# A change to a kernel

A Trainium2 kernel in Tile. Each change is traced through the code before it is run; then its result is given, and at the end why.

## The inputs

From the reference program:

~~~python
D_MODEL = 1024
BATCH = 1
SEQ = 256
DEPTH = 2
N_MIXERS = 2
N_HEADS = 8
HEAD_DIM = D_MODEL // N_HEADS
DIFF_HALF = HEAD_DIM // 2
MOBA_BLOCK = 256
MOBA_TOPK = 3
Q_BLOCK = 128
D_FF = -(-8 * D_MODEL // (3 * 256)) * 256
N_BUCKETS = 32
MAX_EXACT = N_BUCKETS // 2
MAX_DISTANCE = 2048
N_MOBA_LAYERS = (DEPTH + 1) // 2
N_DIFF_LAYERS = DEPTH // 2
RMS_EPS = 1e-6
NEG_INF = -1e30
DEPTH_2 = 1
N_MIXERS_2 = 3
CONF_CONV_WIDTH = 31
POOL_WINDOWS = (2, 4, 8, 16)
POOL_GROUPS = len(POOL_WINDOWS)
POOL_GROUP_DIM = D_MODEL // POOL_GROUPS
SHORT_CONV_WIDTH = 3
FFN_CONV_WIDTH = 3
D_FF_2 = 2816
LN_EPS = 1e-5
N_A = (DEPTH_2 + N_MIXERS_2 - 1) // N_MIXERS_2
N_B = (DEPTH_2 + N_MIXERS_2 - 2) // N_MIXERS_2
N_C = (DEPTH_2 + N_MIXERS_2 - 3) // N_MIXERS_2
_drawn_inputs = setup_inputs
def setup_inputs(seed=0):
    out = dict(first_inputs(seed))
    for name, value in second_inputs(seed + 1).items():
        if name != "x":
            out[name + "_2"] = value
    return out
def setup_inputs(seed=0):
    import zlib
    import numpy as np
    out = dict(_drawn_inputs(seed))
    spreads = {}
    factors = {'mod_b_2': 2.814,
     'norm_pre_mix_2': 5.671,
     'norm_post_mix_2': 6.04,
     'norm_pre_ffn_2': 4.676,
     'norm_post_ffn_2': 6.213,
     'a_pw1_b_2': 8.0,
     'a_dw_b_2': 7.641,
     'a_ln_g_2': 5.156,
     'a_ln_b_2': 8.0,
     'a_pw2_b_2': 8.0,
     'f_dw_b_2': 8.0}
    for name, (base, spread) in spreads.items():
        noise = np.random.default_rng([zlib.crc32(name.encode()), seed]).standard_normal(out[name].shape)
        drawn = base * np.exp(spread * noise) if base else spread * noise
        out[name] = __import__('jax').numpy.asarray(drawn.astype(out[name].dtype))
    for name, factor in factors.items():
        out[name] = (out[name] * factor).astype(out[name].dtype)
    return out
~~~

## The kernel

This version passes the check below.

~~~python
import math
from contextlib import ExitStack
import numpy as np
import concourse.bass as bass
import concourse.tile as tile
from concourse import mybir
from concourse.masks import make_identity
from concourse._compat import with_exitstack
F32 = mybir.dt.float32
F32R = mybir.dt.float32r
AF = mybir.ActivationFunctionType
ALU = mybir.AluOpType
PSUM = bass.MemoryType.PSUM
DRAM = bass.MemoryType.DRAM
P = 128
S = 256
D = 1024
NH = 8
DH = 128
FF = 2816
NK = D // P
EPS = 1e-6
LN_EPS = 1e-5
CW = 31
N_BUCKETS = 32
MAX_DISTANCE = 2048
BIG = 1e30
DVE_TILES = 2
PE_TILES = tuple(range(DVE_TILES, D // P))
UW = S + CW
def bucket_rows():
    exact = N_BUCKETS // 2
    rel = np.maximum(255 - np.arange(384), 0)
    nf = np.maximum(rel, 1).astype(np.float32)
    large = exact + (np.log(nf / np.float32(exact)) / np.float32(math.log(MAX_DISTANCE / exact))
                     * np.float32(N_BUCKETS - exact)).astype(np.int32)
    large = np.minimum(large, N_BUCKETS - 1)
    b = np.where(rel < exact, rel, large)
    return (b[None, :] == np.arange(N_BUCKETS)[:, None]).astype(np.float32)
@with_exitstack
def net(ctx: ExitStack, tc: tile.TileContext, a, out):
    nc = tc.nc
    def pool(name, bufs, **kw):
        return ctx.enter_context(tc.tile_pool(name=name, bufs=bufs, **kw))
    one = pool("one", 1)
    rawp = pool("rawp", 4)
    hlp = pool("hlp", 8)
    coef = pool("coef", 3)
    two = pool("two", 2)
    work = pool("work", 10)
    small = pool("small", 4)
    big = pool("big", 1)
    acc = pool("acc", 4, space=PSUM)
    up = pool("up", 2, space=PSUM)
    tr = pool("tr", 2, space=PSUM)
    dram = pool("dram", 1, space=DRAM)
    newest = {}
    spare = ["v", "oh", "ol"]
    def load(parts):
        if spare:
            raw = big.tile([P, 2048], F32, name="raw0", tag=spare.pop())
        else:
            raw = rawp.tile([P, 2048], F32, name="raw")
        for dst, src in parts(raw):
            nc.sync.dma_start(dst, src)
        return raw
    def parked(*tags):
        rooms = []
        for tag in tags:
            if tag == "q":
                for _ in range(2):
                    t = two.tile([P, 1024], F32R, name="park", tag=tag)
                    rooms.append(t)
            else:
                t = big.tile([P, 2, 1024], F32R, name="park", tag=tag)
                rooms += [t[:, 0, :], t[:, 1, :]]
        return rooms
    def split(raw, blocks=False, rooms=None):
        pieces = []
        for j in range(2):
            r = raw[:, 1024 * j:1024 * j + 1024]
            if rooms:
                h, l = rooms[2 * j], rooms[2 * j + 1]
            else:
                h = hlp.tile([P, 1024], F32R, name="h")
                l = hlp.tile([P, 1024], F32R, name="l")
            if blocks:
                r = raw.rearrange("p (k n) -> p k n", k=8)[:, :, j * P:j * P + P]
                h, l = (t.rearrange("p (k n) -> p k n", k=8) for t in (h, l))
            newest["high"] = nc.scalar.activation(h, r, AF.Copy).ins
            for k in (slice(0, 4), slice(4, 8)) if blocks else (slice(0, 512), slice(512, 1024)):
                newest["split"] = nc.vector.tensor_sub(l[:, k], r[:, k], h[:, k].bitcast(F32)).ins
            pieces.append((h, l))
        return pieces
    def rows_unit(w, k0, c0, rooms=None):
        return split(load(lambda raw: [(
            raw.rearrange("p (k n) -> p k n", k=2),
            w[k0 * P:k0 * P + 256, c0:c0 + 1024].rearrange("(k p) n -> p k n", p=P))]), rooms=rooms)
    def cols_unit(w, c):
        return split(load(lambda raw: [(raw.rearrange("p (k n) -> p k n", k=8),
                                        w[:, c:c + 256].rearrange("(k p) n -> p k n", p=P))]), blocks=True)
    def half_unit(w, q, cols, rooms=None):
        def parts(raw):
            v = raw.rearrange("p (k n) -> p k n", k=4)
            return [(v[:, :, i * 256:i * 256 + 256],
                     w[512 * q:512 * q + 512, c:c + 256].rearrange("(k p) n -> p k n", p=P))
                    for i, c in enumerate(cols)]
        return [tuple(t.rearrange("p (k n) -> p k n", k=2) for t in hl) for hl in split(load(parts), rooms=rooms)]
    def mm3(ps, lh, ll, rh, rl, start, stop):
        nc.tensor.matmul(ps, lh, rh, start=start, stop=False, skip_group_check=True)
        nc.tensor.matmul(ps, lh, rl, start=False, stop=False, skip_group_check=True)
        nc.tensor.matmul(ps, ll, rh, start=False, stop=stop, skip_group_check=True)
    ident = one.tile([P, P], F32, name="ident")
    make_identity(nc, ident)
    ones32 = one.tile([P, 32], F32, name="ones32")
    nc.vector.memset(ones32, 1.0)
    mhalf = one.tile([P, 1], F32, name="mhalf")
    nc.gpsimd.memset(mhalf, -0.5)
    x = one.tile([P, 2, D], F32, name="x")
    def silu_vec(src, name, queue):
        c = one.tile([P, 8], F32, name=name + "_v")
        queue.dma_start(c, src.rearrange("(p k) -> p k", p=P))
        cs = one.tile([P, 8], F32, name=name + "_s")
        nc.scalar.activation(cs, c, AF.Silu)
        return cs
    c1 = silu_vec(a["c"][0], "c1", nc.sync)
    c2 = silu_vec(a["c_2"][0], "c2", nc.gpsimd)
    def halves(t):
        return [t[:, 0:512], t[:, 512:1024]]
    def bcast(vec):
        return bass.AP(tensor=vec.tensor, offset=vec.offset, ap=[[0, P], [1, D]])
    def bcast_coef(vec):
        t = coef.tile([P, D], F32, name="coef")
        nc.sync.dma_start(t, bcast(vec))
        return t
    scratch = dram.tile([18, D], F32, name="scratch")
    bquad = one.tile([P, 256], F32, name="bquad")
    gquad = one.tile([P, 256], F32, name="gquad")
    for t in (bquad, gquad):
        nc.gpsimd.memset(t, 0.0)
    def load_quad(vec, t, queue=nc.sync):
        queue.dma_start(t.rearrange("(g r) n -> g r n", r=32)[:, 0, :], vec.rearrange("(g n) -> g n", g=4))
        return t
    def mod_load(w, j, r, halved=False):
        src = w[:, j * D:j * D + D].rearrange("(p k) n -> p k n", k=8)[:, 2 * r:2 * r + 2, :]
        if halved:
            return load(lambda raw: [(raw[:, 1024 * kk:1024 * kk + 1024], src[:, kk, :]) for kk in range(2)])
        return load(lambda raw: [(raw.rearrange("p (k n) -> p k n", k=2), src)])
    def mod_sum(w, j, c):
        t = None
        for r in range(4):
            raw = mod_load(w, j, r)
            for kk in range(2):
                k = 2 * r + kk
                src = raw[:, 1024 * kk:1024 * kk + 1024]
                if k == 0:
                    t = one.tile([P, D], F32, name="gemv")
                with tc.issue_after(newest["split"]):
                    if k == 0:
                        nc.vector.tensor_scalar(t, src, c[:, 0:1], None, op0=ALU.mult)
                    else:
                        nc.vector.scalar_tensor_tensor(t, src, c[:, k:k + 1], t, op0=ALU.mult, op1=ALU.add)
            yield t if r == 3 else None
    def mod_finish(row, j, g, slot):
        if g is not None:
            gq = load_quad(g, gquad)
            if j % 3 == 1:
                nc.vector.scalar_tensor_tensor(row, row, 1.0, gq, op0=ALU.add, op1=ALU.mult)
            else:
                nc.vector.tensor_mul(row, row, gq)
        nc.sync.dma_start(scratch[slot].rearrange("(g n) -> g n", g=4),
                          row.rearrange("(g r) n -> g r n", r=32)[:, 0, :])
    def quads(ps, c, k, src, start, stop):
        for q in range(4):
            nc.tensor.matmul(ps[32 * q:32 * q + 32, 0:256], c[:, k:k + 1].to_broadcast([P, 32]),
                             src[:, 256 * q:256 * q + 256], start=start, stop=stop,
                             tile_position=(0, 32 * q), skip_group_check=True)
    def mod_vector(w, b, j, g, slot, c):
        bq = load_quad(b[j * D:j * D + D], bquad)
        for t in mod_sum(w, j, c):
            if t is None:
                yield
        ps = tr.tile([P, 512], F32, name="tr")
        for q in range(4):
            nc.tensor.matmul(ps[32 * q:32 * q + 32, 0:256], ones32, t[:, 256 * q:256 * q + 256],
                             start=True, stop=True, tile_position=(0, 32 * q), skip_group_check=True)
        row = work.tile([P, 256], F32, name="row", tag="w")
        nc.vector.tensor_add(row, ps[:, 0:256], bq)
        mod_finish(row, j, g, slot)
        done.add(slot)
        yield
    jobs = []
    for layer in range(3):
        if layer < 2:
            w, b, c = a["ada_w"][layer], a["ada_b"][layer], c1
            gains = [a["norm_g"][layer, i] for i in range(4)]
        else:
            w, b, c = a["mod_w_2"][0], a["mod_b_2"][0], c2
            gains = [a[n][0] for n in ("norm_pre_mix_2", "norm_post_mix_2", "norm_pre_ffn_2", "norm_post_ffn_2")]
        g_of = {0: None, 1: gains[0], 2: gains[1], 3: None, 4: gains[2], 5: gains[3]}
        for j in (1, 0, 2, 4, 3, 5):
            jobs.append((w, b, j, g_of[j], layer * 6 + j, c))
    done = set()
    def background():
        for job in jobs[2:]:
            w, b, j, g, slot, c = job
            yield from mod_vector(w, b, j, g, slot, c)
    bg = background()
    plan = {"left": 0, "slots": 0, "skip": 0}
    def bg_plan(steps, slots, skip=0):
        plan.update(left=steps, slots=slots, skip=skip)
    def bg_step():
        if plan["skip"]:
            plan["skip"] -= 1
            return
        if plan["slots"] <= 0:
            return
        n = -(-plan["left"] // plan["slots"])
        plan["slots"] -= 1
        plan["left"] -= n
        for _ in range(n):
            next(bg, None)
    def fetch(layer, j):
        slot = layer * 6 + j
        while slot not in done:
            next(bg)
        return bcast_coef(scratch[slot])
    def first_norm(T):
        bias = [bquad, gquad]
        gain = work.tile([P, 256], F32, name="gain", tag="w")
        nc.gpsimd.memset(gain, 0.0)
        for i, t in enumerate(bias):
            load_quad(jobs[i][1][jobs[i][2] * D:jobs[i][2] * D + D], t, nc.scalar)
        load_quad(jobs[0][3], gain, nc.scalar)
        sums = [acc.tile([P, 512], F32, name="acc") for _ in range(2)]
        cols = []
        for i in range(2):
            w, b, j, g, slot, c = jobs[i]
            for r in range(4):
                raw = mod_load(w, j, r, r == 3)
                if i == 0 and r == 2:
                    for h in range(2):
                        nc.sync.dma_start(x[:, h, :], a["x"][0, h * P:h * P + P, :])
                for kk in range(2):
                    k = 2 * r + kk
                    quads(sums[i], c, k, raw[:, 1024 * kk:1024 * kk + 1024], k == 0, k == 7)
            row = work.tile([P, 256], F32, name="row", tag="w")
            nc.vector.tensor_add(row, sums[i][:, 0:256], bias[i])
            if i == 0:
                nc.vector.scalar_tensor_tensor(row, row, 1.0, gain, op0=ALU.add, op1=ALU.mult)
            ps = up.tile([P, 512], F32, name="up")
            for m in range(2):
                nc.tensor.transpose(ps[:, m * P:m * P + P], row[:, m * P:m * P + P], ident)
            col = small.tile([P, 4, 2], F32, name="col")
            nc.vector.tensor_copy(col, ps[:, 0:256].rearrange("p (m q r) -> p q m r", m=2, q=4)[:, :, :, 0])
            cols.append(col.rearrange("p q m -> p (q m)"))
            if i == 0:
                for h in range(2):
                    ss = small.tile([P, 2], F32, name="ss")
                    src = halves(x[:, h, :])
                    for n in range(2):
                        squares(ss, n, src[n])
                    r = rstd_of(ss)
                    for n in range(2):
                        t = two.tile([P, 512], F32, name="hn")
                        nc.vector.tensor_scalar(t, src[n], r, None, op0=ALU.mult)
                        ps = tr.tile([P, 512], F32, name="tr")
                        for q in range(4):
                            nc.tensor.transpose(ps[:, q * P:q * P + P], t[:, q * P:q * P + P], ident)
                        nc.scalar.activation(nb[:, 4 * n:4 * n + 4, h * P:h * P + P],
                                             ps.rearrange("p (k n) -> p k n", k=4), AF.Copy)
        for k in range(NK):
            v = nb[:, k, :]
            nc.vector.tensor_scalar(v, v, cols[0][:, k:k + 1], None, op0=ALU.mult)
        def shifted(u):
            for k in (2 * u, 2 * u + 1):
                v = nb[:, k, :]
                with ExitStack() as order:
                    if u:
                        order.enter_context(tc.issue_after(newest["high"]))
                    nc.scalar.activation(T[0][:, k, :], v, AF.Identity, bias=cols[1][:, k:k + 1])
                nc.vector.scalar_tensor_tensor(T[1][:, k, :], v, cols[1][:, k:k + 1], T[0][:, k, :].bitcast(F32),
                                               op0=ALU.add, op1=ALU.subtract)
        return shifted
    nb = big.tile([P, NH, S], F32, name="nb")
    def bias_tiles():
        st = hlp.tile([P, 1024], F32, name="stage", tag="h")
        hot, tab, u, flip = st[0:N_BUCKETS, 0:384], st[0:N_BUCKETS, 384:392], st[0:NH, 400:784], st[:, 800:928]
        nc.gpsimd.dma_start(tab, a["rel_bias"])
        nc.gpsimd.dma_start(hot, a["hot"])
        nc.gpsimd.dma_start(flip, a["flip"])
        ps = tr.tile([P, 512], F32, name="tr")
        nc.tensor.matmul(ps[:NH, 0:384], tab, hot, start=True, stop=True)
        nc.vector.tensor_scalar(u, ps[:NH, 0:384], -1.0, None, op0=ALU.mult)
        nc.vector.memset(u[:, 256:384], BIG)
        d = dram.tile([NH, 384], F32, name="biasrows")
        nc.gpsimd.dma_start(d, u)
        tps = []
        for i in range(2):
            tp = hlp.tile([P, 1024], F32, name="toep", tag="l")
            nc.gpsimd.dma_start(tp.rearrange("p (h n) -> p h n", h=4),
                                bass.AP(tensor=d.tensor, offset=d.offset + 4 * 384 * i,
                                        ap=[[1, P], [384, 4], [1, S]]))
            tps.append(tp)
        yield
        for i, tp in enumerate(tps):
            for j in range(2):
                ps = tr.tile([P, 512], F32, name="tr")
                nc.tensor.matmul(ps, flip, tp[:, 512 * j:512 * j + 512], start=True, stop=True)
                nc.scalar.activation(nb[:, 4 * i + 2 * j:4 * i + 2 * j + 2, :].rearrange("p h n -> p (h n)"), ps,
                                     AF.Copy)
        yield
    lam_init = 0.8 - 0.6 * math.exp(-0.3 * 1)
    nlam = one.tile([P, 1], F32, name="nlam")
    def lam_col():
        v = a["diff_lambda"][0]
        t = work.tile([P, 4, 64], F32, name="lamv", tag="w")
        nc.gpsimd.dma_start(t, bass.AP(tensor=v.tensor, offset=v.offset, ap=[[0, P], [64, 4], [1, 64]]))
        e = small.tile([P, 2], F32, name="lame")
        j = work.tile([P, 64], F32, name="lamj", tag="w")
        for i in range(2):
            nc.vector.scalar_tensor_tensor(j, t[:, 2 * i, :], 1.0, t[:, 2 * i + 1, :], op0=ALU.mult, op1=ALU.mult,
                                           accum_out=e[:, i:i + 1])
        ex = small.tile([P, 2], F32, name="lamx")
        nc.scalar.activation(ex, e, AF.Exp)
        df = small.tile([P, 1], F32, name="lamd")
        nc.vector.tensor_sub(df, ex[:, 1:2], ex[:, 0:1])
        nc.vector.tensor_scalar(nlam, df, -lam_init, None, op0=ALU.add)
    vcol = one.tile([P, 41], F32, name="vcol")
    fcol = one.tile([P, 4, 44], F32, name="fcol")
    dcol = one.tile([P, DVE_TILES, CW], F32, name="dcol")
    def columns():
        r1 = two.tile([41, P], F32, name="rowsa", tag="kk")
        at = 0
        for v, n in ((a["a_pw1_b_2"][0], 16), (a["a_dw_b_2"][0], 8), (a["a_ln_g_2"][0], 8),
                     (a["a_ln_b_2"][0], 8), (a["diff_subln_g"][0], 1)):
            nc.sync.dma_start(r1[at:at + n, :], v.rearrange("(k p) -> k p", p=P))
            at += n
        ps = tr.tile([P, 512], F32, name="tr")
        nc.tensor.transpose(ps[:, :41], r1, ident[:41, :41])
        nc.vector.tensor_copy(vcol, ps[:, :41])
        nc.vector.tensor_scalar(vcol[:, 40:41], vcol[:, 40:41], 1.0 - lam_init, None, op0=ALU.mult)
        for i in range(4):
            rf = two.tile([44, P], F32, name="rowsf", tag="kk")
            v = a["f_dw_b_2"][0] if i == 3 else a["f_dw_w_2"][0, i]
            nc.sync.dma_start(rf, v.rearrange("(k p) -> k p", p=P))
            ps = tr.tile([P, 512], F32, name="tr")
            nc.tensor.transpose(ps[:, :44], rf, ident[:44, :44])
            nc.vector.tensor_copy(fcol[:, i, :], ps[:, :44])
        rd = two.tile([CW, DVE_TILES * P], F32, name="rowsd", tag="kk")
        nc.sync.dma_start(rd, a["a_dw_w_2"][0, :, 0:DVE_TILES * P])
        ps = tr.tile([P, 512], F32, name="tr")
        for t in range(DVE_TILES):
            nc.tensor.transpose(ps[:, t * CW:t * CW + CW], rd[:, t * P:t * P + P], ident[:CW, :CW])
        nc.vector.tensor_copy(dcol.rearrange("p t k -> p (t k)"), ps[:, :DVE_TILES * CW])
    sel = one.tile([P, 32], F32, name="sel")
    taps = one.tile([P, 8, 32], F32, name="taps")
    conv_lhs = {}
    def conv_taps():
        w = a["a_dw_w_2"][0]
        for j in range(4):
            rows = slice(32 * j, 32 * j + 32)
            nc.vector.tensor_copy(sel[rows, :], ident[rows, rows])
        for i in range(2):
            r = work.tile([P, 4, 32], F32, name="tapr", tag="w")
            if i == 1:
                nc.vector.memset(r[96:128, 3, :], 0.0)
            for q in range(4):
                m = 4 * i + q
                n = min(4, CW - 4 * m)
                nc.sync.dma_start(r[32 * q:32 * q + 32, 0:n, :],
                                  bass.AP(tensor=w.tensor, offset=w.offset + 4 * m * D, ap=[[32, 32], [D, n], [1, 32]]))
            ps = tr.tile([P, 512], F32, name="tr")
            nc.tensor.transpose(ps[:, 0:P], r.rearrange("p j c -> p (j c)"), ident)
            nc.vector.tensor_copy(taps[:, 4 * i:4 * i + 4, :].rearrange("p m t -> p (m t)"), ps[:, 0:P])
    def conv_weights(ts):
        for t in ts:
            i = PE_TILES.index(t)
            if i < 4:
                if i % 2 == 0:
                    base = big.tile([P, 2, 8, 4, 32], F32, name="dwl", tag=("oh", "ol")[i // 2])
                d = base[:, i % 2]
            elif i == 4:
                d = one.tile([P, 8, 4, 32], F32, name="dwl4", tag="gemv")
            else:
                d = coef.tile([P, 8, 4, 32], F32, name="dwl5", tag="coef")
            for m in range(8):
                nc.vector.tensor_tensor(d[:, m], taps[:, m, 4 * t:4 * t + 4].unsqueeze(2).to_broadcast([P, 4, 32]),
                                        sel[:, None, :].to_broadcast([P, 4, 32]), op=ALU.mult)
            conv_lhs[t] = d
    b_pw1, b_dw, ln_g, ln_b, subg = (vcol[:, i:j] for i, j in ((0, 16), (16, 24), (24, 32), (32, 40), (40, 41)))
    def squares(ss, i, src):
        junk = one.tile([P, 512], mybir.dt.bfloat16, name="junk")
        nc.scalar.activation(junk, src, AF.Square, scale=1.0 / 32, accum_out=ss[:, i:i + 1])
    def rstd_of(ss):
        v = small.tile([P, 1], F32, name="var")
        nc.gpsimd.tensor_scalar(v, ss[:, 0:1], ss[:, 1:2], EPS, op0=ALU.add, op1=ALU.add)
        r = small.tile([P, 1], F32, name="rstd")
        nc.gpsimd.tensor_tensor(r, v, mhalf, op=ALU.pow)
        return r
    def scaled(src, by, tag="hn"):
        ss = small.tile([P, 2], F32, name="ss")
        ts = []
        for n in range(2):
            squares(ss, n, src[n])
            t = two.tile([P, 512], F32, name="hn", tag=tag)
            nc.vector.tensor_mul(t, src[n], by[n])
            ts.append(t)
        return ts, rstd_of(ss)
    def residual(h, ys, gate):
        ts, r = scaled(ys, halves(gate))
        for n in range(2):
            sl = slice(512 * n, 512 * n + 512)
            nc.vector.scalar_tensor_tensor(x[:, h, sl], ts[n], r, x[:, h, sl], op0=ALU.mult, op1=ALU.add)
    def new_T(name):
        th = big.tile([P, NK, S], F32R, name=name + "h")
        tl = big.tile([P, NK, S], F32R, name=name + "l")
        return th, tl
    def norm_T(h, scale, shift, T):
        ts, r = scaled(halves(x[:, h, :]), scale)
        for n, t in enumerate(ts):
            nc.vector.scalar_tensor_tensor(t, t, r, shift[n], op0=ALU.mult, op1=ALU.add)
        for n, t in enumerate(ts):
            ps = tr.tile([P, 512], F32, name="tr")
            for q in range(4):
                nc.tensor.transpose(ps[:, q * P:q * P + P], t[:, q * P:q * P + P], ident)
            v = ps.rearrange("p (k n) -> p k n", k=4)
            dst = [u[:, 4 * n:4 * n + 4, h * P:h * P + P] for u in T]
            nc.scalar.activation(dst[0], v, AF.Copy)
            nc.vector.tensor_sub(dst[1], v, dst[0].bitcast(F32))
    def tok(T, k, h):
        return [t[:, k, h * P:h * P + P] for t in T]
    def rows_matmul(ps, T, unit, k0, h, nk, ns=(0, 1)):
        last = k0 + 2 == nk
        order = [(i, n) for n in ns for i in range(2)] if last else [(i, n) for i in range(2) for n in ns]
        for i, n in order:
            lh, ll = tok(T, k0 + i, h)
            wh, wl = unit[i]
            sl = slice(512 * n, 512 * n + 512)
            mm3(ps[n], lh, ll, wh[:, sl], wl[:, sl], k0 + i == 0, k0 + i == nk - 1)
    def project(T, w, c0, tags=(), between=None, early=0, before=None):
        ps = [[acc.tile([P, 512], F32, name="acc") for _ in range(2)] for _ in range(2)]
        units = []
        for u in range(4):
            if before:
                before(u)
            units.append(rows_unit(w, 2 * u, c0, parked(*tags) if u == 0 else None))
            bg_step()
            if u == 3:
                for e in range(early):
                    rows_matmul(ps[1], T, units[e], 2 * e, 1, NK)
                    between(3 + e)
            rows_matmul(ps[0], T, units[u], 2 * u, 0, NK)
            if between and u < 3:
                between(u)
        yield 0, ps[0]
        for n in range(2):
            for u in range(early, 4):
                rows_matmul(ps[1], T, units[u], 2 * u, 1, NK, (n,))
        yield 1, ps[1]
    def cols_matmul(ps, T, unit, between=None):
        for b, (wh, wl) in enumerate(unit):
            for k in range(NK):
                mm3(ps[:, b, :], wh[:, k, :], wl[:, k, :], T[0][:, k, :], T[1][:, k, :], k == 0, k == NK - 1)
            if between:
                between()
    def lead(T, w, cols, count):
        units, tiles = [], []
        def half(j, h):
            ps = up.tile([P, 512], F32, name="up")
            for i, (wh, wl) in enumerate(units[j]):
                for kk in range(2):
                    k = 2 * i + kk
                    lh, ll = tok(T, k, h)
                    mm3(ps, lh, ll, wh[:, kk, :], wl[:, kk, :], k == 0, k == NK - 1)
            nc.scalar.activation(tiles[j][:, h, :], ps, AF.Copy)
        for j in range(count):
            units.append([pc for q in range(2) for pc in half_unit(
                w, q, [c + 256 * j for c in cols], parked("v", "nb") if j == q == 0 else None)])
            t = two.tile([P, 2, 512], F32, name="led", tag="q")
            tiles.append(t)
            half(j, 0)
        for j in range(count):
            half(j, 1)
            for b in range(2):
                ps = tr.tile([P, 512], F32, name="tr")
                for i in range(2):
                    for h in range(2):
                        c0 = 256 * i + 128 * b
                        nc.tensor.transpose(ps[:, 256 * i + 128 * h:256 * i + 128 * h + 128],
                                            tiles[j][:, h, c0:c0 + 128], ident)
                yield ps.rearrange("p (b n) -> p b n", b=2)
    def col_blocks(T, w, cols, n, count=2):
        yield from lead(T, w, cols, count)
        for j in range(count, n // 2):
            units = [cols_unit(w, c + 256 * j) for c in cols]
            for b in range(2):
                ps = up.tile([P, 512], F32, name="up")
                pv = ps.rearrange("p (b n) -> p b n", b=2)
                cols_matmul(pv, T, [u[b] for u in units])
                yield pv
    def block(diff, h, blk, q, kk, v, T):
        nk = P * (blk + 1)
        qs = slice(blk * P, blk * P + P)
        vs = slice(h * DH, h * DH + DH)
        nc2 = 2 if diff else 1
        ps = [p.tile([P, 512], F32, name=n) for p, n in ((up, "up"), (tr, "tr"))[:nc2]]
        mn = small.tile([P, 2], F32, name="mn")
        sm = small.tile([P, 2], F32, name="sm")
        e = []
        for c in range(nc2):
            rows = slice(64 * c, 64 * c + 64) if diff else slice(0, P)
            nc.tensor.matmul(ps[c][:, 0:nk], q[rows, qs], kk[rows, 0:nk], start=True, stop=True)
        for c in range(nc2):
            s = work.tile([P, nk], F32, name="sc", tag="w")
            nc.vector.tensor_tensor_reduce(out=s, in0=ps[c][:, 0:nk], in1=nb[:, h, S - nk:], scale=1.0, scalar=3.0e38,
                                           op0=ALU.add, op1=ALU.min, accum_out=mn[:, c:c + 1])
            nc.scalar.activation(s, s, AF.Exp, bias=mn[:, c:c + 1], scale=-1.0, accum_out=sm[:, c:c + 1])
            e.append(s)
        r = small.tile([P, 2], F32, name="rs")
        nc.vector.reciprocal(r[:, 0:nc2], sm[:, 0:nc2])
        if diff:
            rl = small.tile([P, 1], F32, name="rl")
            nc.vector.scalar_tensor_tensor(rl, r[:, 1:2], nlam, sm[:, 0:1], op0=ALU.mult, op1=ALU.mult)
            nc.vector.scalar_tensor_tensor(e[0], e[1], rl, e[0], op0=ALU.mult, op1=ALU.add)
        else:
            nc.vector.tensor_scalar(e[0], e[0], r[:, 0:1], None, op0=ALU.mult)
        if h < 6:
            yield
        yield
        pt = tr.tile([P, 512], F32, name="tr")
        for i in range(blk + 1):
            nc.tensor.transpose(pt[:, i * P:i * P + P], e[0][:, i * P:i * P + P], ident)
        et = work.tile([P, nk], F32, name="et", tag="w")
        nc.scalar.activation(et, pt[:, 0:nk], AF.Copy)
        po = up.tile([P, 512], F32, name="up")
        for i in range(blk + 1):
            lr = (v[:, i, vs], et[:, i * P:i * P + P])
            nc.tensor.matmul(po[:, 0:P], *(lr[::-1] if diff else lr), start=i == 0, stop=i == blk)
        if not diff:
            nc.scalar.activation(T[0][:, h, qs], po[:, 0:P], AF.Copy)
            nc.vector.tensor_sub(T[1][:, h, qs], po[:, 0:P], T[0][:, h, qs].bitcast(F32))
            return
        ss = small.tile([P, 1], F32, name="oss")
        junk = one.tile([P, 512], mybir.dt.bfloat16, name="junk")
        nc.scalar.activation(junk[:, 0:128], po[:, 0:P], AF.Square, scale=r[:, 0:1], accum_out=ss)
        var = small.tile([P, 1], F32, name="ovar")
        nc.gpsimd.tensor_scalar(var, ss, 1.0 / DH, EPS, op0=ALU.mult, op1=ALU.add)
        rn = small.tile([P, 1], F32, name="orstd")
        nc.gpsimd.tensor_tensor(rn, var, mhalf, op=ALU.pow)
        o = work.tile([P, P], F32, name="on", tag="w")
        nc.vector.tensor_scalar(o, po[:, 0:P], r[:, 0:1], rn, op0=ALU.mult, op1=ALU.mult)
        yield
        pn = tr.tile([P, 512], F32, name="tr")
        nc.tensor.transpose(pn[:, 0:P], o, ident)
        nc.scalar.activation(T[0][:, h, qs], pn[:, 0:P], AF.Identity, scale=subg)
        nc.vector.scalar_tensor_tensor(T[1][:, h, qs], pn[:, 0:P], subg, T[0][:, h, qs].bitcast(F32),
                                       op0=ALU.mult, op1=ALU.subtract)
    def attention(diff, T, w_qkv, w_o, first):
        v = big.tile([P, 2, D], F32, name="v")
        for h, ps in project(T, w_qkv, 2 * D, ("oh", "ol"), before=first):
            for n in range(2):
                nc.scalar.activation(v[:, h, 512 * n:512 * n + 512], ps[n], AF.Copy)
        if first:
            next(bias)
            lam_col()
        O = new_T("o")
        pairs = []
        flight, waiting = [], []
        def advance(new=None):
            if new is not None:
                flight.append(new)
            for g in flight[::-1] if new is None else [new] + flight[-2::-1]:
                if next(g, flight) is flight:
                    flight.remove(g)
        def heads(i):
            q, kk = pairs[i]
            for blk in range(2):
                for hh in range(2):
                    waiting.append(lambda hh=hh, blk=blk: block(diff, 2 * i + hh, blk, q[:, hh], kk[:, hh], v, O))
        def step():
            if waiting:
                advance(waiting.pop(0)())
            elif flight:
                advance()
        for i in range(4):
            pq = acc.tile([P, 512], F32, name="acc")
            cols_matmul(pq.rearrange("p (b n) -> p b n", b=2), T, cols_unit(w_qkv, 256 * i), step)
            bg_step()
            pv = pq.rearrange("p (b n) -> p b n", b=2)
            q = two.tile([P, 2, S], F32, name="q")
            nc.scalar.activation(q, pv, AF.Copy, scale=-float(DH // (2 if diff else 1)) ** -0.5)
            pk = acc.tile([P, 512], F32, name="acc")
            cols_matmul(pk.rearrange("p (b n) -> p b n", b=2), T, cols_unit(w_qkv, D + 256 * i), step)
            bg_step()
            kk = two.tile([P, 2, S], F32, name="kk")
            nc.scalar.activation(kk, pk.rearrange("p (b n) -> p b n", b=2), AF.Copy)
            pairs.append((q, kk))
            heads(i)
        step()
        def between(u):
            step()
            while u == 3 and (waiting or flight):
                step()
        yield from project(O, w_o, 0, (), between, 1)
    def swiglu(T, w_in, w_out, hooks):
        NCH = FF // 256
        LAG = 2
        ups, ms, hid, downs = {}, {}, {}, {}
        banks = [[acc.tile([P, 512], F32, name="acc") for _ in range(2)] for _ in range(2)]
        def up_load(j):
            ups[j] = [pc for q in range(2) for pc in half_unit(w_in, q, [256 * j, FF + 256 * j],
                                                               parked("v", "q") if j == q == 0 else None)]
        def up_half(j, h):
            ps = up.tile([P, 512], F32, name="up")
            for i, (wh, wl) in enumerate(ups[j]):
                for kk in range(2):
                    k = 2 * i + kk
                    lh, ll = tok(T, k, h)
                    mm3(ps, lh, ll, wh[:, kk, :], wl[:, kk, :], k == 0, k == NK - 1)
            ms[j, h] = gated(ps)
        def gated(ps):
            g = work.tile([P, 256], F32, name="sg", tag="w")
            nc.scalar.activation(g, ps[:, 0:256], AF.Silu)
            m = work.tile([P, 256], F32, name="m", tag="w")
            nc.vector.tensor_mul(m, g, ps[:, 256:512])
            return m
        def parts(v, shape, room=None):
            mh, ml = room or [work.tile(shape, F32R, name=n, tag="w") for n in ("mh", "ml")]
            nc.scalar.activation(mh, v, AF.Copy)
            nc.vector.tensor_sub(ml, v, mh.bitcast(F32))
            return mh, ml
        def turn(j, h):
            m = ms.pop((j, h))
            ps = tr.tile([P, 512], F32, name="tr")
            for i in range(2):
                nc.tensor.transpose(ps[:, i * P:i * P + P], m[:, i * P:i * P + P], ident)
            m = parts(ps[:, 0:256].rearrange("p (b n) -> p b n", b=2), [P, 2, P])
            for b in range(2):
                hid[2 * j + b, h] = [t[:, b, :] for t in m]
        def up_cols(j):
            units = [cols_unit(w_in, c + 256 * j) for c in (0, FF)]
            kept = two.tile([P, 2, 2, S], F32R, name="kept", tag="q") if j >= NCH - 2 else None
            for b in range(2):
                ps = up.tile([P, 512], F32, name="up")
                cols_matmul(ps.rearrange("p (b n) -> p b n", b=2), T, [u[b] for u in units])
                m = parts(gated(ps), [P, S], kept and [kept[:, b, i] for i in range(2)])
                for h in range(2):
                    hid[2 * j + b, h] = [t[:, h * P:h * P + P] for t in m]
        def down_half(j, h, ns=(0, 1)):
            for n in ns:
                sl = slice(512 * n, 512 * n + 512)
                for b, (wh, wl) in enumerate(downs[j]):
                    mm3(banks[h][n], *hid[2 * j + b, h], wh[:, sl], wl[:, sl],
                        j == 0 and b == 0, j == NCH - 1 and b == 1)
        for j in range(LAG):
            up_load(j)
            up_half(j, 0)
        for j in range(LAG):
            up_half(j, 1)
            turn(j, 0)
            turn(j, 1)
        late = []
        for d in range(NCH):
            ahead = range(d + LAG, min(d + LAG + 1 + (d == NCH - 4), NCH)) if d != NCH - 3 else ()
            for j in ahead:
                up_cols(j)
                bg_step()
                if j in hooks:
                    hooks[j]()
            downs[d] = rows_unit(w_out, 2 * d, 0)
            down_half(d, 0)
            if d < NCH - 3:
                down_half(d, 1)
            else:
                late.append(d)
            bg_step()
        yield 0, banks[0]
        for n in range(2):
            for d in late:
                down_half(d, 1, (n,))
        yield 1, banks[1]
    def conformer(T, w1, w2, b2):
        lw = conv_lhs
        ud = dram.tile([D, UW], F32, name="ud")
        us = {}
        z = None
        for t, pv in enumerate(col_blocks(T, w1, [0, D], NK)):
            if t == 0:
                z = big.tile([P, NK, S], F32, name="z", tag="nb")
            if t == 4:
                conv_weights(PE_TILES[4:])
            sg = work.tile([P, S], F32, name="sg", tag="w")
            nc.scalar.activation(sg, pv[:, 1, :], AF.Sigmoid, bias=b_pw1[:, 8 + t:9 + t])
            if t in PE_TILES:
                u = two.tile([P, UW], F32, name="up", tag="kk")
            else:
                if not us:
                    ub = big.tile([P, DVE_TILES, UW], F32, name="ud", tag="v")
                u = us[t] = ub[:, t, :]
            nc.gpsimd.memset(u[:, 0:CW - 1], 0.0)
            nc.gpsimd.memset(u[:, S + CW - 1:], 0.0)
            nc.vector.scalar_tensor_tensor(u[:, CW - 1:S + CW - 1], pv[:, 0, :], b_pw1[:, t:t + 1], sg,
                                           op0=ALU.add, op1=ALU.mult)
            if t in PE_TILES:
                nc.sync.dma_start(ud[t * P:t * P + P, :], u)
        def conv_dve(ts):
            for t in ts:
                nc.scalar.activation(z[:, t, :], us[t][:, 0:S], AF.Identity, scale=dcol[:, t, 0:1],
                                     bias=b_dw[:, t:t + 1])
            for i in range(1, CW):
                for t in ts:
                    nc.vector.scalar_tensor_tensor(z[:, t, :], us[t][:, i:i + S], dcol[:, t, i:i + 1], z[:, t, :],
                                                   op0=ALU.mult, op1=ALU.add)
        ends = {}
        def conv_pe(t, h):
            ur = hlp.tile([P, 4, P + 28], F32, name="ur", tag="hl"[t % 2])
            for j in range(4):
                src = ud[t * P:t * P + P, h * P + j:]
                nc.sync.dma_start(ur[32 * j:32 * j + 32], bass.AP(tensor=ud.tensor, offset=src.offset,
                                                                ap=[[UW, 32], [32 * UW, 4], [1, P + 28]]))
            ps = acc.tile([P, 512], F32, name="acc")
            for m in range(8):
                for g in range(4):
                    mm = nc.tensor.matmul(ps[32 * g:32 * g + 32, 0:P], lw[t][:, m, g, :], ur[:, g, 4 * m:4 * m + P],
                                          start=m == 0, stop=m == 7, tile_position=(0, 32 * g), skip_group_check=True)
            ends[t, h] = mm.ins
            nc.scalar.activation(z[:, t, h * P:h * P + P], ps[:, 0:P], AF.Identity, bias=b_dw[:, t:t + 1])
        G = new_T("t")
        def ln_stats(h):
            hs = slice(h * P, h * P + P)
            pss = []
            st = small.tile([P, 2, 6], F32, name="bst")
            for n in range(2):
                ps = tr.tile([P, 512], F32, name="tr")
                for q in range(4):
                    with tc.issue_after(ends[max(PE_TILES[0], min(PE_TILES[-1], 4 * n + q + 2)), h]):
                        nc.tensor.transpose(ps[:, q * P:q * P + P], z[:, 4 * n + q, hs], ident)
                nc.vector.bn_stats(st[:, n, :], ps)
                pss.append(ps)
            mv = small.tile([P, 2], F32, name="bmv")
            nc.vector.bn_aggr(mv, st)
            var = small.tile([P, 1], F32, name="var")
            nc.gpsimd.tensor_scalar(var, mv[:, 1:2], LN_EPS, None, op0=ALU.add)
            r = small.tile([P, 1], F32, name="rstd")
            nc.gpsimd.tensor_tensor(r, var, mhalf, op=ALU.pow)
            ts = []
            for n in range(2):
                t = two.tile([P, 512], F32, name="hn")
                nc.vector.tensor_scalar(t, pss[n], mv[:, 0:1], r, op0=ALU.subtract, op1=ALU.mult)
                ts.append(t)
            return ts
        def ln_apply(h, ts):
            hs = slice(h * P, h * P + P)
            for n, t in enumerate(ts):
                ps = up.tile([P, 512], F32, name="up")
                sv = two.tile([P, 4, P], F32, name="sv", tag="kk")
                for q in range(4):
                    nc.tensor.transpose(ps[:, q * P:q * P + P], t[:, q * P:q * P + P], ident)
                for q in range(4):
                    k = 4 * n + q
                    nc.scalar.activation(sv[:, q, :], ps[:, q * P:q * P + P], AF.Silu, scale=ln_g[:, k:k + 1],
                                         bias=ln_b[:, k:k + 1])
                dst = [g[:, 4 * n:4 * n + 4, hs] for g in G]
                nc.scalar.activation(dst[0], sv, AF.Copy)
                nc.vector.tensor_sub(dst[1], sv, dst[0].bitcast(F32))
        conv_dve(range(DVE_TILES))
        for t in PE_TILES:
            conv_pe(t, 0)
        ts = ln_stats(0)
        for t in PE_TILES[:3]:
            conv_pe(t, 1)
        ln_apply(0, ts)
        for t in PE_TILES[3:]:
            conv_pe(t, 1)
        ts = []
        def between(u):
            if u == 0:
                ts.extend(ln_stats(1))
            elif u == 2:
                ln_apply(1, ts)
        bb = two.tile([P, D], F32, name="bb", tag="q")
        nc.sync.dma_start(bb, bcast(b2))
        for h, ps in project(G, w2, 0, (), between):
            ys = []
            for n in range(2):
                y = two.tile([P, 512], F32, name="y", tag="kk")
                nc.vector.tensor_add(y, ps[n], bb[:, 512 * n:512 * n + 512])
                ys.append(y)
            yield h, ys
    def conv_ffn(T, w_up, w_down):
        NT = FF // P
        banks = [[acc.tile([P, 512], F32, name="acc") for _ in range(2)] for _ in range(2)]
        hid, downs = {}, {}
        blocks = col_blocks(T, w_up, [0, FF], NT)
        def up_tile(t):
            pv = next(blocks)
            zz = two.tile([P, 2, S], F32, name="zz", tag="q")
            for b in range(2):
                f = b * 22 + t
                nc.scalar.activation(zz[:, b, :], pv[:, b, :], AF.Identity, scale=fcol[:, 2, f:f + 1],
                                     bias=fcol[:, 3, f:f + 1])
                for i in range(2):
                    lag = 2 - i
                    nc.vector.scalar_tensor_tensor(zz[:, b, lag:], pv[:, b, 0:S - lag], fcol[:, i, f:f + 1],
                                                   zz[:, b, lag:], op0=ALU.mult, op1=ALU.add)
            g = work.tile([P, 256], F32, name="sg", tag="w")
            nc.scalar.activation(g, zz[:, 0, :], AF.Silu)
            m = work.tile([P, 256], F32, name="m", tag="w")
            nc.vector.tensor_mul(m, g, zz[:, 1, :])
            mh = work.tile([P, S], F32R, name="mh", tag="w")
            ml = work.tile([P, S], F32R, name="ml", tag="w")
            nc.scalar.activation(mh, m, AF.Copy)
            nc.vector.tensor_sub(ml, m, mh.bitcast(F32))
            hid[t] = (mh, ml)
        def down_half(t, h, ns=(0, 1)):
            mh, ml = (m[:, h * P:h * P + P] for m in hid[t])
            wh, wl = downs[t // 2][t % 2]
            for n in ns:
                sl = slice(512 * n, 512 * n + 512)
                mm3(banks[h][n], mh, ml, wh[:, sl], wl[:, sl], t == 0, t == NT - 1)
        late = []
        LAG = 2
        for t in range(NT + LAG):
            if t < NT:
                up_tile(t)
                bg_step()
            d = t - LAG
            if d >= 0:
                if d % 2 == 0:
                    downs[d // 2] = rows_unit(w_down, d, 0)
                down_half(d, 0)
                if d < NT - 4:
                    down_half(d, 1)
                else:
                    late.append(d)
        yield 0, banks[0]
        for n in range(2):
            for d in late:
                down_half(d, 1, (n,))
        yield 1, banks[1]
    T = new_T("t")
    shifted = first_norm(T)
    bias = bias_tiles()
    next(bias)
    hooks = ({4: columns, 6: conv_taps}, {5: lambda: conv_weights(PE_TILES[0:2]), 7: lambda: conv_weights(PE_TILES[2:4])})
    stages = []
    for layer in range(2):
        w_qkv, w_o = ((a["moba_w_qkv"][0], a["moba_w_o"][0]), (a["diff_w_qkv"][0], a["diff_w_o"][0]))[layer]
        stages.append((layer, 2, lambda T, l=layer, q=w_qkv, o=w_o: attention(l == 1, T, q, o, None if l else shifted)))
        stages.append((layer, 5, lambda T, l=layer: swiglu(T, a["ffn_w_in"][l], a["ffn_w_out"][l], hooks[l])))
    stages.append((2, 2, lambda T: conformer(T, a["a_pw1_w_2"][0], a["a_pw2_w_2"][0], a["a_pw2_b_2"][0])))
    stages.append((2, 5, lambda T: conv_ffn(T, a["f_up_w_2"][0], a["f_down_w_2"][0])))
    plans = ((12, 10, 2), (16, 17), (12, 12), (20, 17), (0, 0), (4, 4, 4))
    for i, (layer, gate, run) in enumerate(stages):
        bg_plan(*plans[i])
        for h, ys in run(T):
            if h == 0:
                g = fetch(layer, gate)
                if i + 1 < len(stages):
                    l2, j2 = (layer, 3) if gate == 2 else (layer + 1, 0)
                    scale, shift = halves(fetch(l2, j2 + 1)), halves(fetch(l2, j2))
                    T = new_T("o" if i == 4 else "t")
            residual(h, ys, g)
            if i + 1 < len(stages):
                norm_T(h, scale, shift, T)
            else:
                for n in range(2):
                    sl = slice(512 * n, 512 * n + 512)
                    nc.sync.dma_start(out[0, h * P:h * P + P, sl], x[:, h, sl])
_INS = ["x", "c", "rel_bias", "ada_w", "ada_b", "norm_g", "moba_w_qkv", "moba_w_o", "diff_w_qkv", "diff_w_o",
        "diff_lambda", "diff_subln_g", "ffn_w_in", "ffn_w_out", "c_2", "mod_w_2", "mod_b_2", "norm_pre_mix_2",
        "norm_post_mix_2", "norm_pre_ffn_2", "norm_post_ffn_2", "a_pw1_w_2", "a_pw1_b_2", "a_dw_w_2", "a_dw_b_2",
        "a_ln_g_2", "a_ln_b_2", "a_pw2_w_2", "a_pw2_b_2", "f_up_w_2", "f_dw_w_2", "f_dw_b_2", "f_down_w_2"]
def kernel(**inputs):
    import concourse.bacc as _bacc
    from concourse.bass_utils import run_bass_kernel_spmd as _run
    nc = _bacc.Bacc("TRN2", target_bir_lowering=False, num_devices=1)
    arrays, aps = {}, {}
    host = {n: np.ascontiguousarray(inputs[n]) for n in _INS}
    host["hot"] = bucket_rows()
    host["flip"] = np.ascontiguousarray(np.eye(P, dtype=np.float32)[::-1])
    for n, v in host.items():
        arrays[f"in_{n}_dram"] = v
        aps[n] = nc.dram_tensor(f"in_{n}_dram", v.shape, mybir.dt.from_np(v.dtype), kind="ExternalInput").ap()
    out = nc.dram_tensor("out_0_dram", (1, S, D), F32, kind="ExternalOutput").ap()
    with tile.TileContext(nc) as tc:
        net(tc, aps, out)
    r = _run(nc, [arrays], core_ids=[0])
    return r.results[0]["out_0_dram"]
~~~

## The check

Each version is built for the chip and then run in the instruction-level simulator with its race detector on. The run must end, and the outputs must be finite and agree with the reference within bounds. A version can fail by a data race, a semaphore race, a deadlock, NaN or inf, wrong values, a read of memory that it has not written, or a refusal by the build. The simulator fills memory that was never written with NaN and refuses most reads of bytes that still belong to an earlier tile. Tile gives a tile its slot at its first write; tiles of one tag take their slots in the order in which the code first writes them, while other ready work may be reordered; a deadlock over slots is found when the kernel is built.

## Change 1, to the kernel above

~~~diff
--- before.py
+++ after.py
@@ -851,7 +851,7 @@
         stages.append((layer, 5, lambda T, l=layer: swiglu(T, a["ffn_w_in"][l], a["ffn_w_out"][l], hooks[l])))
     stages.append((2, 2, lambda T: conformer(T, a["a_pw1_w_2"][0], a["a_pw2_w_2"][0], a["a_pw2_b_2"][0])))
     stages.append((2, 5, lambda T: conv_ffn(T, a["f_up_w_2"][0], a["f_down_w_2"][0])))
-    plans = ((12, 10, 2), (16, 17), (12, 12), (20, 17), (0, 0), (4, 4, 4))
+    plans = ((12, 10, 2), (22, 17), (6, 12), (20, 17), (0, 0), (4, 4, 4))
     for i, (layer, gate, run) in enumerate(stages):
         bg_plan(*plans[i])
         for h, ys in run(T):
~~~

### Trace

1. One hunk. `plans[1]` goes from `(16, 17)` to `(22, 17)`, and `plans[2]` from `(12, 12)` to `(6, 12)`. No tile, shape or operand changes. What moves is when `bg_step` pulls `mod_vector` steps in stage 1 (swiglu, layer 0) and stage 2 (diff attention). Touched are `gemv`, `bquad`, `gquad`, `raw`, one `tr` bank and one `w` slot per job, and the `scratch` rows.

2. Steps per job: `mod_sum` yields None for r=0..2, each passed on by `yield`. At r=3 the row is built, `done.add(slot)` runs and the final `yield` follows, so a job is 4 steps. `jobs[2:]` holds 16 jobs, 64 steps. The old sum is 12+16+12+20+0+4=64 and the new one 12+22+6+20+0+4=64. After stage 2 both stand at 40, so stages 3 to 5 are unchanged.

3. Are the fetched slots complete? After stage 0 come L0 j5, L1 j1, L1 j0, L1 j2, L1 j4, L1 j3, L1 j5.
   - Stage 1 ends at 34 steps: five whole jobs plus two steps of L1 j3. It fetches slots 5, 7 and 6, all done by its step 12.
   - Stage 2 fetches slots 8, 10 and 9. Slot 9 finishes at its second step.
   - `while slot not in done: next(bg)` would cover a shortage anyway.

4. Stage 1 distribution: `n = -(-left // slots)` gives 22/17→2, 20/16→2, 18/15→2, 16/14→2, 14/13→2, then 12/12→1 for twelve calls. Swiglu makes 9+11=20 calls, so all 17 slots are used. Rows land at steps 4, 8, 12, 16, 20, which are calls 2, 4, 7, 11, 15. Call 7 follows `up_cols(5)`, 11 follows `up_cols(7)`, and 15 follows `up_cols(9)`, ahead of `up_cols(10)`.

5. Can a row at call 7 deadlock tag `w` (10 slots)? Chunks 3, 4 and 5 would want 12 `hid` tiles, so the tail of `up_cols(5)` and the row wait for `down_half(3, ...)`, written later in the code. That down needs hid chunk 3 (already written), `banks` and `downs[3]`. The splits for `downs[3]` need `hlp` slots: 2 (downs[2]) + 4 + 2 = 8 per tag, which fits. They also need `raw`, and the step 12 raw is freed by the accumulate into the existing `gemv`, which does not need the row. So the down proceeds, hid chunk 3 is freed and the row gets its slot. Call 11 is the same with chunk 5.

6. Call 15: chunks 7 and 8 hold 8 slots, and chunk 9 goes into `kept` (tag `q`). The `sg` and `m` of `up_cols(9)` are freed once `kept` is written. The row takes a slot and is freed by its `scratch` DMA, which waits on nothing in `up_cols(10)`. The later `sg` tiles queue behind it without a cycle.

7. Double steps at calls 1 to 5: do two `raw` loads block the weights? At call 5 step 9 opens a new `gemv`, released by job 2's `ones32` matmuls (call 4). Those need a `tr` bank, of which there are two. The earlier occupant is at worst job 1's `ps`, drained by the row at call 2, whose `w` slot comes from `down_half(0)`, earlier in code. The raws therefore drain. `issue_after(newest["split"])` names a vector instruction already traced, so every edge points backwards.

8. The hooks run after calls 5 and 9: `columns` (tr, `kk`) and `conv_taps` (two `w`, tr). The call 4 row precedes `columns`, and its slot comes from `down_half(1)`, already written. At call 9 the row of call 7 is served by `down_half(3)`. `tapr` is freed by a transpose; no row has to come between.

9. New: L1 j3 is half done across the stage boundary. Is its state overwritten? `gemv` has one other user, `dwl4` in the conformer, much later. `bquad` was loaded at step 21; its only other writers are `first_norm` and the next job's `load_quad`, after the row add. `gquad` loads inside `mod_finish`. The column `c` is the constant `c1`. The generator keeps `t`, and no `with` block spans a yield.

10. Stage 2: 6/12→1 six times, then n=0. Rows come at call 2 (V projection, u=1) and call 6 (after the first `pk`). No `block` is live yet, since `heads(0)` follows call 6, so `w` and `tr` are nearly free there. Each `scratch` row is written before `bcast_coef` is traced, and Tile orders that DRAM dependency.

11. Arithmetic per vector is identical, and no space changes. The riskiest new access is the `gemv` partial sum carried from swiglu into attention, closed by `t = one.tile([P, D], F32, name="gemv")` being reallocated only at k == 0 of the next job. Second is the call 15 row on tag `w`, closed by `kept` keeping chunk 9 out of that tag. No fault was found; a pass is forecast, with a small remainder for a slot deadlock.

Verdict before the run: it passes the check (chance of passing: 94 in 100).

### Result

The version passed the check.

## Why change 1 passed

A near version deadlocked:

~~~text
DeadlockException: Deadlock detected!
Tile dwl4_7678 (needed by I-7679, InstTensorTensor from kernel.py::388) is waiting for a slot of tag 'gemv' of pool 'one' (bufs=1); all of that tag's slots are held by gemv_7155.
Tile h_8553 (needed by I-8555, InstActivation from kernel.py::90) is waiting for a slot of tag 'h' (without tag= or offset=, a tile's tag is its name) of pool 'hlp' (bufs=8); all of that tag's slots are held by h_8482, h_8487, h_8529, h_8534, ur_8115, ur_8216, ur_8294, ur_8396.
[cut]
~~~

From that version to this one:

~~~diff
--- before.py
+++ after.py
@@ -852,5 +852,5 @@
     stages.append((2, 2, lambda T: conformer(T, a["a_pw1_w_2"][0], a["a_pw2_w_2"][0], a["a_pw2_b_2"][0])))
     stages.append((2, 5, lambda T: conv_ffn(T, a["f_up_w_2"][0], a["f_down_w_2"][0])))
-    plans = ((12, 10, 2), (30, 17), (0, 0), (20, 17), (0, 0), (4, 4, 4))
+    plans = ((12, 10, 2), (22, 17), (6, 12), (20, 17), (0, 0), (4, 4, 4))
     for i, (layer, gate, run) in enumerate(stages):
         bg_plan(*plans[i])
~~~

The fragile spot is the boundary into the conformer, not the one into attention. `conv_weights` writes `dwl4` under `tag="gemv"`, a tag with one slot. A modulation job takes four background steps, and its `gemv` sum is held from the first step to the last. A job must therefore be whole, or not yet begun, when the conformer writes `dwl4`.

Here `plans` spends 12+22+6+20 = 60 steps before the conformer, exactly 15 jobs. The last job, slot 17, has not begun. It runs in the final stage under `(4, 4, 4)`.

The near version's `(30, 17), (0, 0)` spends 12+30+0+20 = 62. Two steps of slot 17 have run, so its `gemv` is half summed. `(0, 0)` for the conformer supplies no steps, and the fetches there (14, 16, 15) are already done. The remaining steps are written in the final stage.

The message matches: `dwl4_7678` waits for tag `gemv`, held by `gemv_7155`. Tag `h` likely fills behind it, its `ur` tiles waiting on convolutions that need `dwl4` or come after one that does. The rule comes from the code's tags and the message.

On a chip. No chip run of this version is shown, and a pass in the simulator leaves that open.

The trace in hindsight. The forecast was right. Step 2 decided it: "both stand at 40" holds, and the unchanged `(20, 17)` brings 60, a multiple of 4. The trace stopped short of that sum. Step 9 named `dwl4` as the other `gemv` user but dismissed it with "much later", and tested only the boundary into attention, where half a job is harmless.

Step 9 is false in part: `bquad`'s "only other writers are `first_norm` and the next job's `load_quad`" omits the setup `nc.gpsimd.memset(t, 0.0)` and the earlier jobs' `load_quad`; all precede step 21, so the conclusion stands.

The counts in steps 3 to 8 and 10 recount correctly. The result settles step 11's slot-deadlock doubt on tag `w`.

To carry over. When a change redistributes steps of a background generator that holds a one-slot tile across steps, sum the steps up to each stage that reuses that tag, and check that no job is half done there unless that stage's own steps finish it before the reuse.
